# A change to a kernel

A Trainium2 kernel in raw Bass. Each change is traced through the code before it is run; then its result is given, and at the end why.

## The inputs

From the reference program:

~~~python
D_MODEL = 1024
BATCH = 1
SEQ = 512
DEPTH = 2
N_MIXERS = 2
EPS = 1e-6
ATTN_HEADS = 16
ATTN_KV_HEADS = 4
ATTN_HEAD_DIM = D_MODEL // ATTN_HEADS
ATTN_GROUP = ATTN_HEADS // ATTN_KV_HEADS
WINDOW = 128
BLOCK = 128
ROPE_THETA = 500000.0
ROPE_DIM = ATTN_HEAD_DIM // 4
Q_W = ATTN_HEADS * ATTN_HEAD_DIM
KV_W = ATTN_KV_HEADS * ATTN_HEAD_DIM
MEM_LEN = 256
MEM_HEADS = 4
MEM_HEAD_DIM = 128
MEM_W = MEM_HEADS * MEM_HEAD_DIM
LRU_WIDTH = D_MODEL
LRU_BLOCKS = 8
LRU_BLOCK_DIM = LRU_WIDTH // LRU_BLOCKS
LRU_C = 8.0
CONV_WIDTH = 4
CONV_LEFT = (CONV_WIDTH - 1) // 2
ATTN_IN_W = Q_W + 2 * KV_W + MEM_W
LRU_IN_W = 2 * LRU_WIDTH + MEM_W
MIX_OUT_W = Q_W + MEM_W
D_FF = 4 * D_MODEL
NEG = -1e30
GRID_W = 64
WIN_H_MAX = 8
WIN_W = 16
COL_BLOCK = 16
COL_SLAB = 32
NA_HEADS = 8
NA_HEAD_DIM = 64
NA_WIDTH = NA_HEADS * NA_HEAD_DIM
GLA_HEADS = 4
GLA_DK = 64
GLA_DV = 128
GLA_QK_WIDTH = GLA_HEADS * GLA_DK
GLA_V_WIDTH = GLA_HEADS * GLA_DV
GLA_GATE_RANK = 16
GLA_TAU = 16.0
def setup_inputs(seed=0):
    out = dict(first_inputs(seed))
    for name, value in second_inputs(seed + 1).items():
        if name != "x":
            out[name + "_2"] = value
    return out
def setup_inputs(seed=0):
    import zlib
    import numpy as np
    out = dict(_drawn_inputs(seed))
    spreads = {}
    factors = {'mem_norm': 7.019,
     'attn_sinks': 8.0,
     'lru_ba': 36.867,
     'lru_bx': 8.0,
     'ffn1_norm_2': 4.528,
     'na_rpb_2': 3.245,
     'na_gain_2': 16.299,
     'gla_gain_2': 27.004,
     'ffn2_norm_2': 6.389,
     'b_gate_f_2': 2.939,
     'b_gate_b_2': 2.746}
    for name, (base, spread) in spreads.items():
        noise = np.random.default_rng([zlib.crc32(name.encode()), seed]).standard_normal(out[name].shape)
        drawn = base * np.exp(spread * noise) if base else spread * noise
        out[name] = __import__('jax').numpy.asarray(drawn.astype(out[name].dtype))
    for name, factor in factors.items():
        out[name] = (out[name] * factor).astype(out[name].dtype)
    return out
~~~

## The kernel

This version passes the check below. Parts that the changes do not touch are left out, as marked.

~~~python
import itertools
import math
import numpy as np
import concourse.bass as bass
from concourse import mybir
F32 = mybir.dt.float32
F32R = mybir.dt.float32r
I32 = mybir.dt.int32
U8 = mybir.dt.uint8
ALU = mybir.AluOpType
ACT = mybir.ActivationFunctionType
AX_X = mybir.AxisListType.X
P = 128
D = 1024
DT = D // P
S = 512
SB = S // P
# ... lines 18 to 22 left out
WIN_HEADS, WIN_KV, WIN_GROUP, WIN_D = 16, 4, 4, 64
# ... lines 24 to 29 left out
NA_HEADS, NA_D = 8, 64
GLA_HEADS, GLA_DK, GLA_DV = 4, 64, 128
GLA_TAU = 16.0
NEG = -1e30
SLAB_T = 16
# ... lines 35 to 49 left out
    def __init__(self, name, kind, slabs, tiles, blocks, layer=None, group=None, norm=None, next_norm=None, src=None,
                 alpha=None, last=False, tile0=0):
        self.name, self.kind, self.slabs, self.tiles, self.blocks = name, kind, slabs, tiles, blocks
# ... lines 53 to 56 left out
        self.last = last
def plan():
    ph = []
    norm = 0
    for l in range(DEPTH):
        if l == 0:
            ph.append(Phase("in1_0", "proj", 8, 16, 2, norm=norm, layer=0))
            for m in range(DEPTH):
                ph.append(Phase(f"memk{m}", "memory", 2, 16, 2, layer=m))
                ph.append(Phase(f"memv{m}", "memory", 2, 16, 1, layer=m))
            ph.append(Phase("out1_0", "resid", 8, 12, 1, src="mix", alpha=1.0, last=True, next_norm=norm + 1, layer=0))
# ... lines 68 to 102 left out
NORMS = 12
MID = 4
def gained(n):
    return n - (n > MID)
BY_NAME = {_p.name: _p for _p in PHASES}
MEM_SLAB = BY_NAME["memk0"].at["slab"]
MEM_SLABS = 8
IN_TILES = (10, 8, 0, 2, 4, 6, 12, 14)
GATED_TILES = (12, 13, 14, 15, 8, 9, 10, 11, 16, 17, 18, 19, 0, 1, 4, 5, 20, 21, 22, 23, 2, 3, 6, 7)
# ... lines 112 to 119 stand in the diff
PRODUCTS = [(None, None), (0, 0), (0, 1)] + [(s, None) for s in range(1, NSTEP)]
NPROD = len(PRODUCTS)
LAST_OF = [max(j for j, (t, _) in enumerate(PRODUCTS) if t == s) for s in range(NSTEP)]
GLINK = 2
SPREAD = (4, 5, 2, 3)
def level_bank(j, half):
    return 2 * ((2 * j + half + 2 * (j == NPROD - 1)) % 3)
def level_products(H, d):
    if H <= 64:
# ... lines 129 to 132 left out
def program(nc, a, out):
    def sem(name):
        return nc.alloc_semaphore(name)
    base = 16512
    KB = 1024
# ... lines 138 to 143 left out
    w_raw = at("w_raw", [2, SLAB_T * P], F32, o_raw)
    w_hi = at("w_hi", [2, SLAB_T * P], F32R, o_spl)
    w_lo = at("w_lo", [2, SLAB_T * P], F32R, o_spl + 16 * KB)
# ... lines 147 to 158 left out
    mixA_hi = at("mixA_hi", [12, S], F32R, o_big + 32 * KB)
    mixA_lo = at("mixA_lo", [12, S], F32R, o_big + 56 * KB)
# ... lines 161 to 174 left out
    vtok_w = at("vtok_w", [SB, WIN_KV * WIN_D], F32, o_big + 20 * KB)
# ... lines 176 to 195 left out
    nk = at("nk", [4, S], F32, o_big + 56 * KB)
# ... lines 197 to 215 left out
    ident = const("ident", [P])
# ... lines 217 to 225 left out
    tmp = const("tmp", [2, S])
# ... lines 227 to 232 left out
    esink = const("esink", [2, 4])
    rowsum = const("rowsum", [2, 4])
    den = const("den", [4])
    rec = const("rec", [4])
# ... lines 237 to 242 left out
    nsink = const("nsink", [WIN_HEADS])
# ... lines 244 to 248 left out
    gmid = esink[:].rearrange("p u (d f) -> p u d f", d=2)
# ... lines 250 to 252 left out
    mid_sq, mid_ss = tmp[:, 0, :], tmp[:, 1, :]
    ps = nc.alloc_psum_tensor("ps", [P, 8, BANK], F32)
# ... lines 255 to 292 left out
    hid_ready = sem("hid_ready")
    s_ready = sem("s_ready")
    s_read = sem("s_read")
    mx_done = sem("mx_done")
    nm_ready = sem("nm_ready")
    sm_ready = sem("sm_ready")
    exp_done = sem("exp_done")
    esink_done = sem("esink_done")
    pt_psum = sem("pt_psum")
# ... lines 302 to 307 stand in the diff
    ot_hi = sem("ot_hi")
    ot_ready = sem("ot_ready")
    rope_step = sem("rope_step")
    rope_sc = sem("rope_sc")
    rope_in = sem("rope_in")
    rope_t = sem("rope_t")
    rope_u = sem("rope_u")
    rope_done = sem("rope_done")
    vt_psum = sem("vt_psum")
# ... lines 317 to 401 left out
    def window_units():
        us = []
        for pair, half, b in itertools.product(range(2), range(2), range(SB)):
            u = Unit()
            kbs = [k for k in (b - 1, b, b + 1) if 0 <= k < SB]
            u.nk, u.d, u.kind, u.wide, u.nh, u.s_bank = len(kbs), WIN_D, "window", True, 4, 0
            k0 = kbs[0] * P
            heads = [(g, 2 * half + i) for g in range(2) for i in range(2)]
            u.q = [proj[g * WIN_D:(g + 1) * WIN_D, pair * 4 + i, b * P:(b + 1) * P] for g, i in heads]
            u.k = [proj[g * WIN_D:(g + 1) * WIN_D, 8 + pair, k0:k0 + u.nk * P] for g, i in heads]
# ... lines 412 to 424 stand in the diff
        us = []
        q0, nh = ((12, 4), (16, 2))[l]
        hi, lo, t0 = ((mixA_hi, mixA_lo, 8), (mixM_hi, mixM_lo, 0))[l]
        for b, h0 in itertools.product(range(SB), range(0, MEM_HEADS, nh)):
            u = Unit()
            u.nk, u.d, u.kind, u.layer, u.nh = MEM // P, MEM_D, "memory", l, nh
            u.q = [proj[:, q0 + h0 + i, b * P:(b + 1) * P] for i in range(nh)]
            u.k = [mk[l][:, h0 + i, :] for i in range(nh)]
            u.mask, u.scale = None, MEM_D ** -0.5
            u.v = [[mv[l][:, kb, (h0 + i) * MEM_D:(h0 + i + 1) * MEM_D] for i in range(nh)] for kb in range(2)]
            u.s_bank, u.pt_bank, u.o_bank, u.ot_bank = ((0, 4, 2, 3), (4, 5, 6, 6))[l]
            u.wide, u.o_col, u.ot_col = False, 0, 256 * l
            u.last, u.ntile = True, nh
            u.hi = [hi[:, t0 + h0:t0 + h0 + nh, b * P:(b + 1) * P]]
            u.lo = [lo[:, t0 + h0:t0 + h0 + nh, b * P:(b + 1) * P]]
            us.append(u)
        return us
    def near_units(l):
        us = []
        for half in range(2):
            for j in range(NCB):
                c0 = j * CB + NA_OFF[j]
                u = Unit()
                u.nk, u.d, u.kind, u.j, u.half, u.nh, u.s_bank = 2, NA_D, "near", j, half, 4, 0
                u.q, u.k = [], []
                for h in (half * 4 + i for i in NEAR_ORDER):
                    lo = NA_D * (h % 2)
                    u.q.append(nq[lo:lo + NA_D, h // 2, j * P:(j + 1) * P])
                    u.k.append(nk[lo:lo + NA_D, h // 2, :].rearrange("p (r c) -> p r c", c=COLS)
# ... lines 454 to 458 left out
                u.v = [[vtok_n[:, j, kb, (half * 4 + i) * NA_D:(half * 4 + i + 1) * NA_D] for i in NEAR_ORDER]
                       for kb in range(2)]
                u.pt_bank, u.o_bank, u.ot_bank = 2, 4, 5
                u.wide, u.o_col, u.ot_col = False, 0, 0
                u.last, u.ntile, u.nf = half == 1, 4, NCB * l + j
                u.hi = [mixN_hi[:, t, j * P:(j + 1) * P] for t in range(4)]
                u.lo = [mixN_lo[:, j, t, :] for t in range(4)]
                us.append(u)
        return us
    SECTIONS = {"window": window_units() + memory_units(0), "mem1": memory_units(1),
                "near0": near_units(0), "near1": near_units(1)}
    un = fin = 0
    for name, us in SECTIONS.items():
# ... lines 472 to 476 left out
    def score_sb(u):
        if u.n < 2:
            return sc_first[u.n][:]
        rows = sc_n if u.kind == "near" else sc_m if u.kind == "memory" and u.layer else sc
        return rows[:, u.n % 2, :, 0:u.nk * P]
    def turned(u):
        if u.kind == "memory" and u.layer:
            return pt_m[:, u.n % 2].rearrange("p b h k -> p b (h k)")
        return (pt_n if u.kind == "near" else pt)[:, u.n % 2, 0:u.nk, :]
    def turned_ps(u):
        if u.nh == 2:
            return ps[:, u.pt_bank, :].rearrange("p (b c) -> p b c", b=u.nk)
        return ps[:, u.pt_bank:u.pt_bank + u.nk, :]
    def score_ps(u):
        if u.wide:
            return ps[:, 0:4, :].rearrange("p (g b) k -> p g (b k)", g=2)[:, :, 0:2 * u.nk * P]\
                .rearrange("p g (h k) -> p g h k", h=2)
        return ps[:, u.s_bank:u.s_bank + u.nh // 2, :].rearrange("p b (h k) -> p (b h) k", h=2)
# ... lines 495 to 505 left out
        half = len(pieces) // 2
# ... lines 507 to 535 left out
    def _(sp):
# ... lines 537 to 543 left out
        sp.dma_start(ident[:], a["ident"]).then_inc(const_in, 16)
        sp.dma_start(na_mask[:], a["na_mask"]).then_inc(const_in, 16)
        for p in PHASES:
            w = p.tiles * P
            if p.name == "in1_1":
                sp.wait_ge(o_psum, SECTIONS["window"][-1].n + 1)
# ... lines 550 to 568 left out
    def _(pool):
# ... lines 570 to 573 left out
        for step, half in enumerate((4, 2, 1)):
# ... lines 575 to 577 left out
        def rope_halves(n):
# ... lines 579 to 583 left out
            t0 = ROPE_TILES[2 * n]
            for lane in (0, WIN_D):
                for to, src in ((lane, lane + 8), (lane + 8, lane)):
                    pool.dma_start(rope_r[to:to + 8, :, :], proj[src:src + 8, t0:t0 + 2, :]).then_inc(rope_in, 16)
# ... lines 588 to 697 left out
        for p in PHASES:
            if p.name == "out1_1":
                n = gained(MIX_NEXT)
                squares(n, lambda m: pool.wait_ge(evac, 3 * m + half_out(0, 0)), 4)
                for b in range(4):
                    pool.wait_ge(half_sq, b + 1)
                    pool.wait_ge(ssq_ready, 4 + b + DT * n)
                    pool.tensor_tensor(ssq[:], ssq[:], tmp[:, b % 2, :], ALU.add).then_inc(ssq_ready, 1)
# ... lines 706 to 721 left out
    def _(pe):
# ... lines 723 to 789 left out
        def first_out(q, k0, k1):
            s = MEM_SLAB + MEM_SLABS + q
            if k0 == 0:
                pe.wait_ge(lo_done, s + 1)
                if q == 0:
                    pe.wait_ge(evac, EV0 + Q * s)
                    pe.wait_ge(ot_ready, SECTIONS["window"][15].f + 1)
# ... lines 797 to 819 left out
        def near_out(p):
            l, s0 = p.layer - 2, p.at["slab"] + 2
            by_row = dict(j=NCB, r=ROWS)
            pe.wait_ge(ot_ready, SECTIONS[f"near{l}"][-1].f + 1)
# ... lines 824 to 838 left out
        def memory_slab(n):
            s, l, part = MEM_SLAB + n, n // 4, n % 4
# ... lines 841 to 854 left out
            pe.wait_ge(lo_done, MEM_SLAB + 4 * l + 4)
# ... lines 856 to 866 left out
        def scores(u):
            if u.n:
                pe.wait_ge(s_read, u.n)
            if u.kind == "memory" and u.layer == 0:
                pe.wait_ge(evac, EV0 + Q * (MEM_SLAB + 4))
# ... lines 872 to 879 left out
        def turn_probs(u):
            pe.wait_ge(exp_done, u.n + 1)
            if u.kind == "window" and u.nk == 3:
                pe.wait_ge(evac, EV0 + Q * (MEM_SLAB + sum(m < u.n for m in MEM_UNITS)))
            if u.n:
                pe.wait_ge(pt_ready, u.n)
            for kb in range(u.nk):
                for i in range(u.nh):
                    last = pe.transpose(turned_ps(u)[:, kb, i * P:(i + 1) * P],
                                        score_sb(u)[:, i, kb * P:(kb + 1) * P], ident[:])
            last.then_inc(pt_psum, 1)
        def weigh(u):
            pe.wait_ge(pt_ready, u.n + 1)
            if u.n:
                pe.wait_ge(o_ready, u.n)
            for i in range(u.nh):
                for kb in range(u.nk):
# ... lines 897 to 902 stand in the diff
            else:
                pe.wait_ge(o_ready, u.n + 1)
            if u.f:
                pe.wait_ge(ot_ready, u.f)
            for t in range(u.ntile):
                last = pe.transpose(ps[:, u.ot_bank, u.ot_col + t * P:u.ot_col + (t + 1) * P],
                                    out_row(u)[:, t * P:(t + 1) * P], ident[:])
            last.then_inc(ot_psum, 1)
        def attention(us):
            for u in us[:2]:
                if us is not SECTIONS["window"]:
                    scores(u)
            for n, u in enumerate(us):
                turn_probs(u)
                if n + 2 < len(us):
# ... lines 918 to 928 stand in the diff
            turn_out(us[-1])
            first_out(1, 6, 8)
            pe.wait_ge(ot_ready, us[-1].f + 1)
        def half_slab(s, b, bank, ready=None):
            for k in range(DT):
                if ready is not None:
                    pe.wait_ge(xg_ready, ready + k + 1)
                t = (b * DT + k) * P
# ... lines 937 to 941 left out
        def gated(p):
            l, s0 = p.layer - 2, p.at["slab"]
            us = SECTIONS[f"near{l}"]
# ... lines 945 to 954 left out
            def levels(j):
# ... lines 956 to 961 left out
                for half in range(2):
# ... lines 963 to 969 left out
                    heads = [(slice(GLA_DK * n, GLA_DK * (n + 1)), ps[:, level_bank(j, half) + n, :]) for n in range(2)]
                    if j == 0:
                        for b in range(SB):
                            cols = slice(b * P, (b + 1) * P)
                            for rows, to in heads:
                                last = pe.matmul(to[:, cols], gqk[rows, 2 + half, cols], gqk[rows, half, cols],
                                                 start=True, stop=True)
                    else:
                        for c0, s0_, t0, w in level_products(STEPS[s], d):
                            for rows, to in heads:
                                last = pe.matmul(to[:, c0:c0 + w], dec[rows, s % 3, 1, half, s0_:s0_ + P],
                                                 dec[rows, s % 3, 0, half, t0:t0 + w], start=True, stop=True)
                    last.then_inc(a_psum, 1)
            def turn_gated():
                pe.wait_ge(evac, EV0 + Q * (s0 + 6))
                for half in range(2):
                    pe.wait_ge(a_read, places + 2 * (NPROD - 2) + half)
                    for b in range(2):
                        for h in range(4):
                            last = pe.transpose(ps[:, (4, 0)[half] + b, h * P:(h + 1) * P],
                                                gv[:, h, (2 * half + b) * P:(2 * half + b + 1) * P], ident[:])
# ... lines 991 to 1133 left out
        def mixer():
# ... lines 1135 to 1161 left out
            def out(h, part, b, k0=0, k1=4):
# ... lines 1163 to 1165 left out
                if h and b == 0 and part == 0:
                    pe.wait_ge(ot_ready, M1[-1].f + 1)
# ... lines 1168 to 1205 left out
            pe.wait_ge(ot_ready, M1[-1].f + 1)
# ... lines 1207 to 1252 left out
    def _(act):
        def split_high(s, q, w, i=0, stride=0):
            act.wait_ge(slab_in[q], 16 * (s // 2 + 1) + 8 * stride * i)
            if not (isinstance(i, int) and s < 2):
                act.wait_ge(mm_done, Q * (s - 1) + Q * stride * i)
            act.activation(w_hi[:, q, 0:w], w_raw[:, q, 0:w], ACT.Copy).then_inc(hi_done, 1)
        def pick(t, j):
            return t[:, bass.ds(j, 1), :].rearrange("p a s -> p (a s)")
        def each_slab(p, epilogue, first=0, after=None):
            s0, n2 = p.at["slab"], p.slabs // 2
            w = max(p.tiles, p.next_tiles) * P
            def body(i, split):
                for q in range(2):
                    ahead = p.name == "out1_0" and isinstance(i, int) and i == q == 0
                    if ahead:
                        act.wait_ge(slab_in[0], 16 * (s0 // 2 + 2))
                        act.wait_ge(mm_done, Q * (s0 + 1))
                        for n, done in enumerate((out_hi, hi_done)):
                            h = slice(6 * P * n, 6 * P * (n + 1))
                            act.activation(w_hi[:, 0, h], w_raw[:, 0, h], ACT.Copy).then_inc(done, 1)
# ... lines 1273 to 1288 left out
        def epilogue(p):
            s0 = p.at["slab"]
            def relu2(i, q):
                for b in range(2):
                    j = 4 * i + (2 * q + b)
                    act.wait_ge(hval, j + (p.at["hid"] + 1))
                    act.activation(pick(hid_hi, j), tmp[:, b, :], ACT.Copy).then_inc(hid_h, 1)
            def swiglu(i, q):
                j = 2 * i + q
                act.wait_ge(evac, 2 * Q * i + (EV0 + Q * (s0 + q) + 2))
                act.activation(tmp[:, 0, :], tmp[:, 0, :], ACT.Silu).then_inc(silu_done, 1)
                act.wait_ge(hval, j + (p.at["hid"] + 1))
                act.activation(pick(hid_hi, j), tmp[:, 1, :], ACT.Copy).then_inc(hid_h, 1)
            def resid(i, q):
                if not p.last or p.next_norm == NORMS - 1:
                    return
                for b in range(p.blocks):
# ... lines 1306 to 1309 left out
                    act.activation(pick(xg_hi, m), pick(x, m), ACT.Copy, scale=g).then_inc(xg_h, 1)
            def proj_done(i, q):
                if p.name == "in1_0" and 2 * i + q == p.slabs - 1:
                    exponentials(SECTIONS["window"][0], 0)
            return {"relu2": relu2, "swiglu": swiglu, "resid": resid,
                    "proj": proj_done if p.name == "in1_0" else lambda i, q: None}[p.kind]
        def rms(n):
            act.wait_ge(ss_mm, gained(n) + 1)
            act.activation(r_bc[:], ps[:, 7, :], ACT.Sqrt, bias=(eps2_c if n == MID + 1 else eps_c)[:],
                           scale=1.0 / D).then_inc(ss_rt, 1)
            if n == MID + 1:
                act.wait_ge(mid_mm, 1)
                act.activation(sq[:], ps[:, 6, :], ACT.Sqrt, bias=eps_c[:], scale=1.0 / D).then_inc(mid_rt, 1)
        def memory_high():
            for k in range(DT):
                act.wait_ge(mem_g, k + 1)
                act.activation(mem_hi[:, k, :], mem_raw[:, k, :], ACT.Copy).then_inc(mem_h, 1)
        def first_tables(slab):
# ... lines 1328 to 1330 left out
            if slab == 2:
                act.wait_ge(mem_ss, 1)
                act.activation(mem_rms, ps[:, 6, 0:MEM], ACT.Sqrt, bias=eps_c[:], scale=1.0 / D).then_inc(mem_rt, 1)
            if slab == 3:
                memory_high()
            if slab == 1:
                values([vtok_w[:, 2 * n:2 * n + 2, :].rearrange("p b d -> p (b d)") for n in range(2)],
                       NVT["window"])
# ... lines 1339 to 1341 left out
        def exponentials(u, n):
            s_ = score_sb(u)
            act.wait_ge(nm_ready, u.n + 1)
            if n >= 2:
                act.wait_ge(rec_done, u.n - 1)
            for i in range(u.nh):
                last = act.activation(s_[:, i, :], s_[:, i, :], ACT.Exp, bias=nmx[:, u.n % 2, i:i + 1],
                                      accum_out=rowsum[:, u.n % 2, i:i + 1])
            last.then_inc(exp_done, 1)
            if u.kind == "window":
                act.wait_ge(sm_ready, u.n + 1)
                act.activation(esink[:, u.n % 2, :], smx[:, u.n % 2, :], ACT.Exp).then_inc(esink_done, 1)
        def take_turned(u, n):
            act.wait_ge(pt_psum, u.n + 1)
            if n >= 2:
                act.wait_ge(o_psum, u.n - 1)
            act.activation(turned(u), turned_ps(u), ACT.Copy).then_inc(pt_ready, 1)
        def attention(us):
            if us is not SECTIONS["window"]:
                exponentials(us[0], 0)
            for n, u in enumerate(us):
                alone = u.kind == "window" and n not in MEM_UNITS
                if alone:
                    take_turned(u, n)
                if n + 1 < len(us):
# ... lines 1367 to 1372 stand in the diff
        def values(dsts, n0):
            for n, dst in enumerate(dsts):
                act.wait_ge(vt_psum, n0 + n + 1)
                act.activation(dst, ps[:, 4 + n % 2, :], ACT.Copy).then_inc(vt_ready, 1)
        def mixer():
            lam = lam_s
            def split(s):
                split_high(s, s % 2, SLAB_T * P)
            def first_tap(n):
# ... lines 1382 to 1425 left out
            def high(n):
                act.wait_ge(y_done, n + 1)
                act.activation(mixL_hi[:, n, :], l_y[:, n % 2, :], ACT.Copy).then_inc(y_hi, 1)
            def next_high(h, b):
                m = 4 * h + b
                act.wait_ge(evac, half_out(h, b))
                if h:
                    if b >= 2:
                        act.wait_ge(ssq_ready, DT * gained(MIX_NEXT) + 3 + b)
                    act.activation(tmp[:, b % 2, :], x[:, m, :], ACT.Square).then_inc(half_sq, 1)
                act.activation(xg_hi[:, m, :], x[:, m, :], ACT.Copy, scale=v("norm", DT * MIX_NEXT + m)).then_inc(xg_h, 1)
# ... lines 1437 to 1474 left out
        def gated(p):
# ... lines 1476 to 1514 left out
            def weighed(half):
# ... lines 1516 to 1518 left out
                act.activation(gfin[:, h, :], ps[:, h, :], ACT.Copy, scale=v("gla_gain", l)).then_inc(gy_raw, 1)
# ... lines 1520 to 1522 left out
            def turned_values(j):
                act.wait_ge(vt_psum, NVT[f"near{l}"] + j + 1)
                bank = (2, 4)[j % 2]
                act.activation(vtok_n[:, j], ps[:, bank:bank + 2, :], ACT.Copy).then_inc(vt_ready, 1)
            def square(u):
                act.wait_ge(o_ready, u.n + 1)
# ... lines 1529 to 1533 left out
            act.activation(gqk[:, 0:2, :], gqk[:, 0:2, :], ACT.Copy, scale=GLA_DK ** -0.5).then_inc(gprep, 1)
# ... lines 1535 to 1563 left out
            for n, u in enumerate(us):
# ... lines 1565 to 1569 left out
                if n == 1:
                    act.wait_ge(g_out, 2 * (l + 1))
                    act.activation(mixG_hi[:], gfin[:], ACT.Copy).then_inc(gy_hi, 1)
# ... lines 1573 to 1580 left out
        def near_out(p):
            l = p.layer - 2
            for m in range(DT):
                act.wait_ge(evac, EV0 + Q * (p.at["slab"] + 2) + m + 1)
                act.activation(xg_hi[:, m, :], x[:, m, :], ACT.Copy, scale=v("norm", DT * p.next_norm + m)).then_inc(xg_h, 1)
# ... lines 1586 to 1589 left out
        for q in range(2):
            act.wait_ge(x_in[q], 16)
            for m in range(4 * q, 4 * q + 4):
                act.activation(xg_hi[:, m, :], x[:, m, :], ACT.Copy, scale=v("norm", m)).then_inc(xg_h, 1)
            if q == 0:
                act.wait_ge(slab_in[0], 16)
                for n, done in enumerate((first_hi, hi_done)):
                    h = slice(DT * P * n, DT * P * (n + 1))
                    act.activation(w_hi[:, 0, h], w_raw[:, 0, h], ACT.Copy).then_inc(done, 1)
# ... lines 1599 to 1602 left out
        for n, p in enumerate(PHASES):
# ... lines 1604 to 1625 left out
            if p.kind == "swiglu" and p.group == 0 and p.name in ("up2_0_0_0", "up2_1_0_0"):
                act.wait_ge(cw_in, 16 * (int(p.name[4]) + 1))
                act.activation(codew_hi[:], codew_raw[:], ACT.Copy).then_inc(cw_hi_done, 1)
        act.wait_ge(evac, EV0 + Q * TOTAL["slab"])
        act.wait_ge(hid_ready, TOTAL["hid"])
        act.activation(tmp[:, 0, :], x[:, DT - 1, :], ACT.Square).then_inc(end_sq, 1)
        act.wait_ge(ss_mm, gained(NORMS - 1) + 1)
        act.activation(den[:].unsqueeze(2), ps[:, 4:8, 0:1], ACT.Sqrt, bias=eps_c[:], scale=1.0 / D).then_inc(end_rt, 1)
    @blk.vector
    def _(dve):
        def pick(t, j):
            return t[:, bass.ds(j, 1), :].rearrange("p a s -> p (a s)")
        def split_low(s, q, w, i=0, stride=0):
            dve.wait_ge(hi_done, (s + 1) + stride * i)
            dve.tensor_tensor(w_lo[:, q, 0:w], w_raw[:, q, 0:w], w_hi[:, q, 0:w].bitcast(F32), ALU.subtract)\
                .then_inc(lo_done, 1)
# ... lines 1642 to 1661 left out
        def epilogue(p):
# ... lines 1663 to 1681 left out
            def relu2(i, q):
                buffers_free(i, q)
                for b in range(2):
                    block_done(i, q, b)
                    dve.tensor_tensor(tmp[:, b, :], ps[:, 2 * q + b, :], r_bc[:], ALU.mult).then_inc(evac, Q // 2)
# ... lines 1687 to 1695 left out
            def swiglu(i, q):
                j = 2 * i + q
                buffers_free(i, q)
                for b in range(2):
                    block_done(i, q, b)
                    dve.tensor_tensor(tmp[:, b, :], ps[:, 2 * q + b, :], r_bc[:], ALU.mult).then_inc(evac, Q // 2)
                read(i, q, 1)
                dve.wait_ge(silu_done, j + (p.at["swi"] + 1))
                dve.tensor_tensor(tmp[:, 1, :], tmp[:, 0, :], tmp[:, 1, :], ALU.mult).then_inc(hval, 1)
# ... lines 1705 to 1707 left out
            def resid(i, q):
# ... lines 1709 to 1716 left out
                if p.name == "out1_0" and isinstance(i, int) and i == q == 0:
# ... lines 1718 to 1721 left out
                    dve.tensor_tensor(w_lo[:, 0, 6 * P:12 * P], w_raw[:, 0, 6 * P:12 * P],
                                      w_hi[:, 0, 6 * P:12 * P].bitcast(F32), ALU.subtract).then_inc(lo_done, 1)
# ... lines 1724 to 1734 left out
        def rms(n):
            dve.wait_ge(ss_rt, gained(n) + 1)
            dve.reciprocal(r_bc[:], r_bc[:]).then_inc(r_ready, 1)
            dve.wait_ge(r_ready, gained(n) + 1)
        def middle_norm(slab):
            if slab == 1:
                dve.wait_ge(mid_rt, 1)
                dve.reciprocal(sq[:], sq[:]).then_inc(mid_r, 1)
# ... lines 1743 to 1747 left out
        def memory_gains():
            dve.wait_ge(mem_rt, 1)
            dve.reciprocal(mem_rms, mem_rms).then_inc(mem_r, 1)
# ... lines 1751 to 1754 left out
        def memory_low():
            for k in range(DT):
                dve.wait_ge(mem_h, k + 1)
                dve.tensor_tensor(mem_lo[:, k, :], mem_raw[:, k, :], mem_hi[:, k, :].bitcast(F32), ALU.subtract)\
# ... lines 1759 to 1770 left out
        def memory_slab(n):
            s, l, part = MEM_SLAB + n, n // 4, n % 4
# ... lines 1773 to 1781 left out
        def front(u, n):
# ... lines 1783 to 1792 left out
            elif u.mask is not None:
# ... lines 1794 to 1799 left out
            dve.tensor_reduce(mx[:, 0:u.nh], s_, AX_X, ALU.max).then_inc(mx_done, 1)
            dve.wait_ge(mx_done, u.n + 1)
            if n >= 2:
                dve.wait_ge(exp_done, u.n - 1)
                if u.kind == "window":
                    dve.wait_ge(esink_done, u.n - 1)
            if u.kind == "window":
                sinks = nsink[:, u.sink:u.sink + 4]
                dve.scalar_tensor_tensor(out=nmx[:, u.n % 2, :], in0=mx[:], scalar=-1.0, in1=sinks, op0=ALU.mult,
                                         op1=ALU.min).then_inc(nm_ready, 1)
                dve.wait_ge(nm_ready, u.n + 1)
                dve.tensor_tensor(smx[:, u.n % 2, :], nmx[:, u.n % 2, :], sinks, ALU.subtract)\
# ... lines 1812 to 1827 stand in the diff
                              ps[:, u.o_bank, u.o_col:u.o_col + u.nh * u.d].rearrange("p (h d) -> p h d", h=u.nh),
                              rec[:, 0:u.nh].unsqueeze(2).to_broadcast([P, u.nh, u.d]), ALU.mult).then_inc(o_ready, 1)
        def near_var(u):
            dve.wait_ge(nss_done, u.nf + 1)
            dve.tensor_scalar(nvar[:], nss[:], 1.0 / (NA_HEADS * NA_D), EPS, ALU.mult, ALU.add).then_inc(nvar_done, 1)
        def near_scale(u):
            dve.wait_ge(npow_done, u.nf + 1)
            dve.wait_ge(o_ready, u.n + 1)
            dve.tensor_scalar(out_row(u), out_row(u), npow[:], None, ALU.mult).then_inc(on_ready, 1)
        def finish(u, between=None):
            dve.wait_ge(ot_psum, u.f + 1)
            src = ps[:, u.ot_bank, u.ot_col:u.ot_col + u.ntile * P]
            if u.kind == "near":
                parts = [(src[:, t * P:(t + 1) * P], u.hi[t], u.lo[t],
                          v("na_gain", 4 * (u.nf // NCB) + t)) for t in range(4)]
                for s_, hi, lo, g in parts:
                    last = dve.tensor_scalar(hi, s_, g, None, ALU.mult)
                last.then_inc(ot_hi, 1)
                if between is not None:
                    between()
                dve.wait_ge(ot_hi, u.f + 1)
                for s_, hi, lo, g in parts:
                    last = dve.scalar_tensor_tensor(out=lo, in0=s_, scalar=g, in1=hi.bitcast(F32), op0=ALU.mult,
                                                    op1=ALU.subtract)
                last.then_inc(ot_ready, 1)
            else:
                s_ = src.rearrange("p (t q) -> p t q", t=u.ntile)
                dve.tensor_copy(u.hi[0], s_).then_inc(ot_hi, 1)
                dve.wait_ge(ot_hi, u.f + 1)
                dve.tensor_tensor(u.lo[0], s_, u.hi[0].bitcast(F32), ALU.subtract).then_inc(ot_ready, 1)
        def attention(us):
            for n, u in enumerate(us[:2]):
# ... lines 1860 to 1872 stand in the diff
            finish(us[-1])
        rope_n = [0]
        def rope_link(ins):
            rope_n[0] += 1
            ins.then_inc(rope_step, 1)
            dve.wait_ge(rope_step, rope_n[0])
        def rope_angles():
            dve.wait_ge(win_in, 32)
            rope_link(dve.tensor_copy(rope_ang[:], rope_pos[:]))
# ... lines 1882 to 1900 left out
        def rope(n):
# ... lines 1902 to 1905 left out
            dve.tensor_tensor(tmp[:, n % 2, :], rope_r[:, n % 2, :], rope_sin[:], ALU.mult).then_inc(rope_t, 1)
# ... lines 1907 to 1909 left out
            dve.tensor_tensor(tile, tile, tmp[:, n % 2, :], ALU.add).then_inc(rope_done, 1)
        def lam_tables():
# ... lines 1912 to 1920 left out
            link(dve.reciprocal(z, z))
# ... lines 1922 to 1932 left out
        def mixer():
# ... lines 1934 to 1938 left out
            def split(s):
                split_low(s, s % 2, SLAB_T * P)
# ... lines 1941 to 2093 left out
        def gated(p):
# ... lines 2095 to 2121 left out
            def place(j):
                s, d = PRODUCTS[j]
                for half in range(2):
                    dve.wait_ge(a_psum, places + 2 * j + half + 1)
                    bank, heads = level_bank(j, half), slice(2 * half, 2 * half + 2)
# ... lines 2127 to 2146 left out
            def inverse():
                dve.wait_ge(grt_done, l + 1)
                dve.reciprocal(ginv[:], ginv[:]).then_inc(gr_done, 1)
# ... lines 2150 to 2164 left out
            def gate_low():
                dve.wait_ge(gy_hi, l + 1)
                dve.tensor_tensor(mixG_lo[:], gfin[:], mixG_hi[:].bitcast(F32), ALU.subtract).then_inc(gy_ready, 1)
# ... lines 2168 to 2268 left out
        dve.tensor_scalar(nsink[:], v("sinks", 0, WIN_HEADS), -1.0, None, ALU.mult).then_inc(hb_done, 1)
# ... lines 2270 to 2290 left out
        for half, add, done in ((4, 1, 1), (2, 1, 2), (1, DT - 2, 0)):
# ... lines 2292 to 2329 left out
        dve.reciprocal(rec[:], den[:]).then_inc(end_r, 1)
# ... lines 2331 to 2337 left out
def slabs_of(w, order, per_slab, ktiles):
    k, m = w.shape
    t = w.reshape(ktiles, P, m // P, P).transpose(2, 1, 0, 3)[order]
    n = len(order) // per_slab
    t = t.reshape(n, per_slab, P, ktiles * P).transpose(0, 2, 1, 3)
    return np.ascontiguousarray(t.reshape(n, P, per_slab * ktiles * P))
def layout(i):
    f = {k: np.asarray(val) for k, val in i.items()}
    a = {}
    a["x"] = np.ascontiguousarray(f["x"][0].T.reshape(DT, P, S).transpose(1, 0, 2))
    a["mem"] = np.ascontiguousarray(f["mem"][0].T.reshape(DT, P, MEM).transpose(1, 0, 2))
# ... lines 2349 to 2357 left out
    put("norm", np.concatenate([feature_tiles(n) for n in norms + [f["final_norm_2"]]], axis=1))
    put("conv_w", f["lru_conv_w"][0].reshape(CONV, DT, P).transpose(2, 1, 0).reshape(P, DT * CONV))
# ... lines 2360 to 2363 left out
    put("b_gate", np.concatenate([feature_tiles(f[n][l]) for l in range(DEPTH) for n in ("b_gate_f_2", "b_gate_b_2")],
# ... lines 2365 to 2369 left out
    sinks = f["attn_sinks"][0].reshape(2, 2, 2, 2).transpose(0, 2, 1, 3).ravel()
    put("sinks", np.broadcast_to(sinks, (P, WIN_HEADS)))
    freq = np.float32(500000.0) ** (np.float32(-2.0) * np.arange(8, dtype=np.float32) / np.float32(16))
    lane = np.arange(P) % WIN_D
    put("inv_freq", np.where(lane < 8, -freq[lane % 8], np.where(lane < 16, freq[lane % 8], 0)).astype(np.float32)[:, None])
    a["vecs"] = cols
    a["ident"] = np.eye(P, dtype=np.float32)
# ... lines 2377 to 2398 left out
    cw = np.zeros((DEPTH, D, P), np.float32)
    cw[..., 0:16], cw[..., 32:48] = f["w_in_2"][..., 3072:3088], f["w_in_2"][..., 3088:3104]
    a["codew"] = np.ascontiguousarray(cw.reshape(DEPTH, DT, P, P).transpose(0, 2, 1, 3))
    for l in range(DEPTH):
        kv = f["w_mem_kv"][l]
        a[f"memk{l}"] = slabs_of(kv[:, :512], range(4), 2, DT)
        a[f"memv{l}"] = np.ascontiguousarray(kv[:, 512:].reshape(2, 4, P, 512).transpose(0, 2, 1, 3).reshape(2, P, 2048))
    w = f["attn_w_in"][0]
    heads = [h for i_ in range(4) for h in (i_, 4 + i_)] + [h for i_ in range(4) for h in (8 + i_, 12 + i_)]
    wq = w[:, :1024].reshape(D, WIN_HEADS, WIN_D)[:, heads].reshape(D, 1024)
    a["in1_0"] = slabs_of(np.concatenate([wq, w[:, 1024:]], axis=1),
                          [t for t0 in IN_TILES for t in (t0, t0 + 1)], 2, DT)
    tiles = [t for t0 in (0, 2, 8, 4, 10, 6, 12, 14, 16, 18) for t in (t0, t0 + 1)]
    a["in1_1"] = slabs_of(f["lru_w_in"][0], tiles, 2, DT)
    g = np.stack([f["lru_wa"][0, 0], f["lru_wx"][0, 0], f["lru_wa"][0, 1], f["lru_wx"][0, 1]], axis=1)
# ... lines 2414 to 2420 stand in the diff
        for h in range(2):
            a[f"up1_{l}_{h}"] = slabs_of(f["w_up"][l], range(16 * h, 16 * h + 16), 2, DT)
            a[f"down1_{l}_{h}"] = slabs_of(f["w_down"][l][2048 * h:2048 * (h + 1)], range(8), 1, 16)
        for n in range(2):
            wg_, wu, wd = (f[f"ffn{n + 1}_{x}_2"][l] for x in ("wg", "wu", "wd"))
            both = np.concatenate([wg_, wu], axis=1)
            j0 = 0
            for h, nj in enumerate((12, 10)):
                order = [o for j in range(j0, j0 + nj) for o in (j, 22 + j)]
                a[f"up2_{l}_{n}_{h}"] = slabs_of(both, order, 2, DT)
                a[f"down2_{l}_{n}_{h}"] = slabs_of(wd[j0 * P:(j0 + nj) * P], range(8), 1, nj)
                j0 += nj
        w2 = np.ascontiguousarray(f["w_in_2"][l][:, :3072])
        a[f"in2_{l}"] = slabs_of(w2, list(GATED_TILES), 2, DT)
        rows = [f["w_out_2"][l][512:], f["w_out_2"][l][near_feat]]
        a[f"out2_{l}"] = np.concatenate([slabs_of(r, range(4 * h, 4 * h + 4), 4, 4) for r in rows for h in range(2)])
    return a
def kernel(**inputs):
# ... lines 2439 to 2448 left out
    return np.ascontiguousarray(r.results[0]["out_dram"].reshape(D, S).T)[None]
~~~

## The check

Each version is built for the chip and then run in the instruction-level simulator with its race detector on. The run must end, and the outputs must be finite and agree with the reference within bounds. A version can fail by a data race, a semaphore race, a deadlock, NaN or inf, wrong values, a read of memory that it has not written, or a refusal by the build. The simulator fills memory that was never written with NaN and refuses most reads of bytes that still belong to an earlier tile. The race detector takes semaphore waits and drains, with what follows from them, as order. Queue order serves between TensorE's matmuls and transposes, except in the row-tile case below; on another engine it does not order a compute instruction's write after an earlier compute instruction's read, whatever the distance. It also counts as data races, when nothing orders them, two engines on one PSUM bank and 32-partition quadrant, reads included; two matmuls from different row tiles of one tiling mode into one bank and quadrant; and two Pool instructions in which different Q7 cores both read or both write the same 16 partitions, the cores being counted from each operand's start partition. A wait on an engine's compute instruction covers its earlier compute instructions. Most reads of SBUF or PSUM bytes last written under another tensor's name are refused, padding included.

## Change 1, to the kernel above

~~~diff
--- before.py
+++ after.py
@@ -112,8 +112,8 @@
 NEAR_BLOCKS = ((16, 17), (18, 19)) + ((),) * 6
 NEAR_OUT = ((), (), (0,), (1,), (2,), (3,), (4,), (5,))
 ROPE_TILES = (8, 9, 0, 1, 2, 3, 4, 5, 6, 7)
-MEM_UNITS = (0, 3, 7, 8, 11, 12, 15, 16)
-MEM_SPLITS = {1: 2, 6: 3, 9: 4, 10: 5, 12: 6, 13: 7, 16: 8, 17: 9}
+MEM_UNITS = (0, 3, 4, 7, 8, 11, 12, 15)
+MEM_SPLITS = {0: 2, 3: 3, 4: 4, 7: 5, 8: 6, 11: 7, 12: 8, 15: 9}
 OUT_FILL = {17: (0, 0, 4), 18: (0, 4, 8), 19: (1, 0, 4)}
 STEPS = [256, 128] + LEVELS
 NSTEP = len(STEPS)
@@ -302,6 +302,7 @@
     pt_ready = sem("pt_ready")
     o_psum = sem("o_psum")
     den_done = sem("den_done")
+    rec_read = sem("rec_read")
     rec_done = sem("rec_done")
     o_ready = sem("o_ready")
     ot_psum = sem("ot_psum")
@@ -412,13 +413,13 @@
             u.mask = win_mask[:, (kbs[0] - b + 1) * P:(kbs[0] - b + 1 + u.nk) * P]\
                 .unsqueeze(1).to_broadcast([P, 2, u.nk * P])
             u.scale = WIN_D ** -0.5
-            u.v = [[vtok_w[:, kb, (2 * pair + g) * WIN_D:(2 * pair + g + 1) * WIN_D] for g, i in heads] for kb in kbs]
+            u.v = [[vtok_w[:, kb, (2 * pair + g) * WIN_D:(2 * pair + g + 1) * WIN_D] for g in range(2)] for kb in kbs]
             u.sink = (2 * pair + half) * 4
             u.pt_bank, u.o_bank, u.o_col, u.ot_bank, u.ot_col = 4, 7, 0, 7, 256
             u.last, u.ntile = True, 2
-            t0 = 4 * pair + half
-            u.hi = [mixA_hi[:, t0:t0 + 3:2, b * P:(b + 1) * P]]
-            u.lo = [mixA_lo[:, t0:t0 + 3:2, b * P:(b + 1) * P]]
+            t0 = 4 * pair + 2 * half
+            u.hi = mixA_hi[:, t0:t0 + 2, b * P:(b + 1) * P]
+            u.lo = mixA_lo[:, t0:t0 + 2, b * P:(b + 1) * P]
             us.append(u)
         return us
     def memory_units(l):
@@ -897,6 +898,22 @@
                     last = pe.matmul(ps[:, u.o_bank, u.o_col + i * u.d:u.o_col + (i + 1) * u.d],
                                      turned(u)[:, kb, i * P:(i + 1) * P], u.v[kb][i], start=(kb == 0), stop=(kb == u.nk - 1))
             last.then_inc(o_psum, 1)
+        def weigh_window(u):
+            pe.wait_ge(rec_done, u.n + 1)
+            if u.n:
+                pe.wait_ge(o_ready, u.n)
+            for i in range(2):
+                for g in range(2):
+                    h = 2 * g + i
+                    last = pe.matmul(ps[g * WIN_D:(g + 1) * WIN_D, u.ot_bank, u.ot_col + i * P:u.ot_col + (i + 1) * P],
+                                     rec[:, h:h + 1].to_broadcast([P, WIN_D]), ident[:], start=True, stop=True)
+            last.then_inc(ot_psum, 1)
+            pe.wait_ge(pt_ready, u.n + 1)
+            for kb in range(u.nk):
+                for g in range(2):
+                    last = pe.matmul(ps[g * WIN_D:(g + 1) * WIN_D, u.o_bank, u.o_col:u.o_col + 2 * P], u.v[kb][g],
+                                     turned(u)[:, kb, 2 * g * P:2 * (g + 1) * P], start=(kb == 0), stop=(kb == u.nk - 1))
+            last.then_inc(o_psum, 1)
         def turn_out(u):
             if u.kind == "near":
                 pe.wait_ge(on_ready, u.nf + 1)
@@ -918,11 +935,14 @@
                     scores(us[n + 2])
                 if n in OUT_FILL and n + 2 >= len(us):
                     first_out(*OUT_FILL[n])
-                if n and us[n - 1].last:
+                if n and us[n - 1].kind == "memory":
                     turn_out(us[n - 1])
                 if n in MEM_UNITS:
                     memory_slab(MEM_UNITS.index(n))
-                weigh(u)
+                if u.kind == "window":
+                    weigh_window(u)
+                else:
+                    weigh(u)
                 if n in OUT_FILL and n + 2 < len(us):
                     first_out(*OUT_FILL[n])
             first_out(1, 4, 6)
@@ -1367,6 +1387,12 @@
                     exponentials(us[n + 1], n + 1)
                 if not alone:
                     take_turned(u, n)
+                if u.kind == "window":
+                    act.wait_ge(o_psum, u.n + 1)
+                    if n:
+                        act.wait_ge(o_ready, u.n)
+                    act.activation(tmp[:, 1, 0:2 * P], ps[:, u.ot_bank, u.ot_col:u.ot_col + 2 * P], ACT.Copy)\
+                        .then_inc(rec_read, 1)
                 if us is SECTIONS["window"] and n in MEM_SPLITS:
                     split = MEM_SLAB + MEM_SPLITS[n]
                     split_high(split, split % 2, SLAB_T * P)
@@ -1812,16 +1838,25 @@
                     .then_inc(sm_ready, 1)
             else:
                 dve.tensor_scalar(nmx[:, u.n % 2, 0:u.nh], mx[:, 0:u.nh], -1.0, None, ALU.mult).then_inc(nm_ready, 1)
+        def inverse_window(u):
+            dve.wait_ge(exp_done, u.n + 1)
+            dve.wait_ge(esink_done, u.n + 1)
+            dve.tensor_tensor(den[:], rowsum[:, u.n % 2, :], esink[:, u.n % 2, :], ALU.add).then_inc(den_done, 1)
+            dve.wait_ge(den_done, u.n + 1)
+            dve.reciprocal(rec[:], den[:]).then_inc(rec_done, 1)
+        def finish_window(u):
+            dve.wait_ge(rec_read, u.n + 1)
+            dve.wait_ge(o_psum, u.n + 1)
+            o = tmp[:, 0, 0:2 * P]
+            dve.tensor_tensor(o, ps[:, u.o_bank, u.o_col:u.o_col + 2 * P], tmp[:, 1, 0:2 * P], ALU.mult).then_inc(o_ready, 1)
+            dve.wait_ge(o_ready, u.n + 1)
+            o = o.rearrange("p (t q) -> p t q", t=2)
+            dve.tensor_copy(u.hi, o).then_inc(ot_hi, 1)
+            dve.wait_ge(ot_hi, u.f + 1)
+            dve.tensor_tensor(u.lo, o, u.hi.bitcast(F32), ALU.subtract).then_inc(ot_ready, 1)
         def back(u):
             dve.wait_ge(exp_done, u.n + 1)
-            if u.kind == "window":
-                dve.wait_ge(esink_done, u.n + 1)
-                dve.tensor_tensor(den[:], rowsum[:, u.n % 2, :], esink[:, u.n % 2, :], ALU.add)\
-                    .then_inc(den_done, 1)
-                dve.wait_ge(den_done, u.n + 1)
-                dve.reciprocal(rec[:], den[:]).then_inc(rec_done, 1)
-            else:
-                dve.reciprocal(rec[:, 0:u.nh], rowsum[:, u.n % 2, 0:u.nh]).then_inc(rec_done, 1)
+            dve.reciprocal(rec[:, 0:u.nh], rowsum[:, u.n % 2, 0:u.nh]).then_inc(rec_done, 1)
             dve.wait_ge(rec_done, u.n + 1)
             dve.wait_ge(o_psum, u.n + 1)
             dve.tensor_tensor(out_sb(u).rearrange("p (h d) -> p h d", h=u.nh),
@@ -1860,13 +1895,18 @@
                 if us is not SECTIONS["window"]:
                     front(u, n)
             for n, u in enumerate(us):
+                if u.kind == "window":
+                    inverse_window(u)
                 if n + 2 < len(us):
                     front(us[n + 2], n + 2)
                 if us is SECTIONS["window"] and n in MEM_UNITS:
                     memory_slab(MEM_UNITS.index(n))
-                back(u)
-                if n and us[n - 1].last:
-                    finish(us[n - 1])
+                if u.kind == "window":
+                    finish_window(u)
+                else:
+                    back(u)
+                    if n and us[n - 1].kind != "window" and us[n - 1].last:
+                        finish(us[n - 1])
                 if us is SECTIONS["window"] and n in MEM_SPLITS:
                     split = MEM_SLAB + MEM_SPLITS[n]
                     split_low(split, split % 2, SLAB_T * P)
@@ -2414,7 +2454,9 @@
     a["gates"] = np.ascontiguousarray(g.reshape(DT, 4, P, P).transpose(2, 0, 1, 3).reshape(P, DT, 4 * P))
     for l in range(DEPTH):
         if l == 0:
-            a["out1_0"] = slabs_of(f["w_out"][0], range(8), 1, 12)
+            wo = f["w_out"][0]
+            pairs = wo[:1024].reshape(WIN_HEADS, WIN_D, D)[heads].reshape(1024, D)
+            a["out1_0"] = slabs_of(np.concatenate([pairs, wo[1024:]]), range(8), 1, 12)
         else:
             rows = [f["w_out"][1][512 * k:512 * (k + 1)] for k in range(3)]
             a["out1_1"] = np.concatenate([slabs_of(r, range(4 * h, 4 * h + 4), 4, 4) for h in range(2) for r in rows])
~~~

### Trace

1. The diff, hunk by hunk.
 - `MEM_UNITS`: memory slabs now run at units 0,3,4,7,8,11,12,15. `MEM_SPLITS`: splits 2..9 follow the same units (slabs `MEM_SLAB+2..+9`, buffers by parity).
 - New semaphore `rec_read`.
 - `window_units`: `u.v` holds 2 entries per block; `t0 = 4*pair + 2*half`; `hi/lo` are plain access patterns.
 - PE `weigh_window`: reciprocal broadcast into bank 7 columns 256:512, output into columns 0:256, on partition halves.
 - PE `attention`: `turn_out` only after memory units.
 - ACT: copies bank 7 columns 256:512 to `tmp[:,1,0:256]`.
 - DVE: `inverse_window` and `finish_window`; `back` loses its window arm.
 - DVE `attention`: new order.
 - `layout`: rows of `out1_0` are permuted by `heads`.

2. Values. The broadcast matmul gives out[m,q] = sum over p of rec[p,h]*ident[p,q] = rec[q,h], for h=2g+i at columns i*128. The output matmul gives V_g transposed times `turned[:,kb,2g*P:2(g+1)*P]`, which holds heads 2g and 2g+1. Both land with lane g*64+d and column i*128+q, so the product is aligned. For pair 1, half 1, t0=6, covering tiles 6 and 7; their queries sit in `pair*4+i` = 6,7 with lanes g. `heads` lists (8+i_,12+i_) for tile 4+i_, and `wo[...][heads]` uses the same list. `MIX_OUT_W` is 1536 rows, so 12 K tiles remain. Values close.

3. PSUM bits in bank 7. Each g covers two whole quadrants. The reciprocal matmuls each start and stop. For output, kb=0 with `start` on g=0 clears quadrants 0-1, and g=1 clears quadrants 2-3. The second kb therefore finds its own bits set. All contractions start at partition 0, so no different row tiles arise. PE may write PSUM at start partition 64. Closed.

4. Do three engines meet on bank 7? PE at unit n+1 waits `o_ready` n+1 before writing. DVE's multiply was preceded by `dve.wait_ge(rec_read, u.n + 1)`, so ACT's read is covered. ACT reads only after `act.wait_ge(o_psum, u.n + 1)`, when PE has finished. Closed by those three waits.

5. SBUF reuse.
 - `tmp[:,1]`: ACT waits `o_ready` u.n, covering DVE's last read. At unit 0, `o_psum` follows `rec_done` 1, which covers earlier DVE rope work.
 - `tmp[:,0]`: the next multiply overwrites what the low subtraction read. Between them DVE increments and waits `den_done`, a wait that covers the earlier subtraction.
 - `rec`: overwritten only after the prior `o_psum` wait. `rowsum` and `esink`: ACT at n>=2 waits `rec_done` u.n-1. Closed.

6. Counts. Window units add one each to `rec_done`, `ot_psum`, `o_psum`, `o_ready`, `ot_hi`, `ot_ready`. After unit 15 all stand at 16, and memory unit 16 continues: `turn_out` waits `o_ready` 17 and `ot_ready` 16; `finish` waits `ot_psum` 17. DVE at n=16 skips `finish` because us[15] is a window. At n=17..19 it finishes 16..18, then `finish(us[-1])`. PE matches. Closed.

7. The plain attention loop, unit n. ACT's exponentials of n+1 need `nm_ready` n+2, given by DVE in its trip n-1. DVE `inverse_window(n)` needs `exp_done` n+1, given in ACT's trip n-1. ACT's wait on `o_psum` n+1 needs PE's `rec_done` n+1 and `pt_ready` n+1, both earlier. Without memory slabs there is no cycle.

8. Bank 6. A window with nk=3 turns into banks 4,5,6 and waits `evac` for every slab at a unit below it. The new `MEM_UNITS` are exactly b=0 or b=3, all nk=2, using banks 4 and 5. At n=5 the count is 3, for units 0,3,4. Closed.

9. The splits. ACT's `split_high` for s waits `mm_done` Q*(s-1).
 - n=0: split 2 needs slab 0's products, issued by PE at n=0 before `weigh_window(0)`. Fine.
 - n=3: split 3 needs slabs 0 and 1; slab 1 runs at n=3. Fine.
 - n=4: split 4 goes into the buffer of slab 2 and waits Q*(MEM_SLAB+3).
 Is slab 2's buffer finished, and the count reached, at PE's n=4?

10. The value parts. `memv` is cut as `kv[:,512:].reshape(2,4,P,512)`, so slab 2 is the lower half of the contraction and slab 3 the upper half. The value result is 2 token blocks by 512 columns, which is 1024 fp32 columns or two banks. During a window unit scores hold banks 0-3, turned probabilities 4-5 and outputs 7, leaving only bank 6 of 512 columns. One part therefore completes one bank over the whole contraction, needing both slabs. The printed `pe.wait_ge(lo_done, MEM_SLAB + 4 * l + 4)` agrees: it waits for slab 3's split, not for s+1. So part 2 (slab index 2) and part 3 both read the buffers of slabs 2 and 3. The increments of `mm_done` in `memory_slab` are in left-out lines.

11. What did the earlier schedule allow? Old splits 4 and 5 came at n=9 and 10, after parts 2 and 3 at 7 and 8. Old split 8 came at n=16, where PE also issued part 3 of layer 1, after `turn_probs(16)`. ACT at that point held `pt_psum` 17, which does not cover part 3; only `mm_done` >= Q*(MEM_SLAB+7) could protect slab 6's buffer there. That version passes a race detector, so this count must be reached only after part 3's reads of the even slab. Part 2 alone must leave it short, with the remainder added inside part 3.

12. Apply that at n=4 in the new version. ACT's split 4 waits `mm_done` Q*(MEM_SLAB+3), which needs part 3. PE issues `memory_slab(3)` at n=7, after `turn_probs(7)`, which waits `exp_done` 8. ACT has issued exponentials only through unit 5 and stands in the split of trip 4. PE passes unit 5 at most as far as `pt_ready`, then stops. DVE waits too, for `hi_done` of split 4. Nothing advances: a cycle ACT -> PE part 3 -> ACT exponentials.

13. Could it be otherwise? If part 2 completed the count by itself, split 4 would overwrite `w_hi` slot 0 at n=4 while part 3 at n=7 still needs slab 2's weights, and results would be wrong instead. Only if part 3 never touches slab 2 would the schedule hold, and step 10's bank count speaks against that. Split 8 at n=12 against part 3 at n=15 has the same shape.

14. Weighing. The new window arithmetic, bank 7 sharing and counts all close. The memory split schedule does not: it moves split 4 ahead of the second value part. The passing schedule's protection at unit 16 points to a count that includes part 3, so the first failure is expected as a standstill at window unit 4. The left-out increments leave some doubt.

Verdict before the run: it deadlocks (chance of passing: 27 in 100).

### Result

The version deadlocked.

~~~text
DeadlockException: Deadlock detected!
simulate(): machine quiescent with 8 timeline(s) still parked — deadlock:
  Core 0: PE waits for DVE, DVE waits for ACT, ACT waits for PE.
  The program has branches, so an instruction said to be still to come may never run.
  Core 0: PE is stuck at I-2431 (EventSemaphore, just before kernel.py:908): rec_done (Sem153) is 5 and must be >= 6. DVE I-13965 (Reciprocal, kernel.py:1846) would add 1, but comes 3 instructions after I-13960, where DVE is stuck; 38 more instructions would add to it.
  Core 0: DVE is stuck at I-13960 (TensorTensor, kernel.py:1666): hi_done (Sem110) is 12 and must be >= 13. ACT I-11277 (Activation, kernel.py:1278) would add 1, but ACT is stuck at it; 105 more instructions would add to it.
  Core 0: ACT is stuck at I-11277 (Activation, kernel.py:1278): mm_done (Sem112) is 40 and must be >= 44. PE I-2506 (Matmult, kernel.py:861) would add 4, but comes 66 instructions after I-2431, where PE is stuck; 229 more instructions would add to it.
  Core 0: SP is stuck at I-229 (DMACopy, kernel.py:563): lo_done (Sem111) is 12 and must be >= 13. DVE I-13960 (TensorTensor, kernel.py:1666) would add 1, but DVE is stuck at it; 115 more instructions would add to it.
  Core 0: PL is stuck at I-1135 (TensorTensor, kernel.py:598): evac (Sem113) is 52 and must be >= 76. DVE I-14027 (TensorCopy, kernel.py:1807) would add 4, but comes 40 instructions after I-13960, where DVE is stuck; 210 more instructions would add to it.
~~~

## Trying a fix

Step 12 found it. ACT's split 4 needs `mm_done` 44 but has 40; PE in `weigh_window(5)` needs `rec_done` 6 but has 5; DVE waits for `hi_done` 13. Splits 4 and 8 must follow part 3 at units 7 and 15; later splits shift, keeping 7 at unit 11.

~~~diff
--- before.py
+++ after.py
@@ -114,5 +114,5 @@
 ROPE_TILES = (8, 9, 0, 1, 2, 3, 4, 5, 6, 7)
 MEM_UNITS = (0, 3, 4, 7, 8, 11, 12, 15)
-MEM_SPLITS = {0: 2, 3: 3, 4: 4, 7: 5, 8: 6, 11: 7, 12: 8, 15: 9}
+MEM_SPLITS = {0: 2, 3: 3, 7: 4, 8: 5, 9: 6, 11: 7, 15: 8, 16: 9}
 OUT_FILL = {17: (0, 0, 4), 18: (0, 4, 8), 19: (1, 0, 4)}
 STEPS = [256, 128] + LEVELS
~~~

At units 7 and 15 PE issues part 3 before `weigh_window`, so ACT's later splits 4 and 8 find their counts. Split 4 precedes slab 4 at unit 8; 5 and 6 precede units 11 and 12; 7 precedes part 2 at unit 12, which likely waits for it. Split 9 comes before `first_out(1, 0, 4)`. The order stays ascending. The remaining risk is a race or aliasing in left-out lines or in the untested bank 7 code. Chance of passing: 85 in 100.

The patched version passed the check.

The run confirms the new order of splits and shows no race or wrong value; the patched version was not run on a chip. The patch cures the cycle, keeping `MEM_UNITS` and giving up the early places of splits 4, 5, 6, 8 and 9. Moving 8 was not tested alone. That part 2 "likely waits" for split 7 rests on the printed `pe.wait_ge(lo_done, MEM_SLAB + 4 * l + 4)`, which asks for that split at `l` = 1. "Untested bank 7 code" is false: the first run had passed `weigh_window(4)`.

## Why change 1 failed

Engines run their queues in order, so a refill must not wait for a count whose last increment lies, on another engine, behind a wait that only work coming after that refill can meet. The rule comes from the code and the message: no wait in this cycle can be met. Before the change splits 4 and 8 stood at 9 and 16, with part 3 at 8 and 16. A chip would hang as well (not run).

The trace in hindsight. Steps 11 and 12 decided it, by inferring that the `mm_done` count needs part 3.

Step 12's cycle, "ACT -> PE part 3 -> ACT exponentials", is in the code, but PE met another one first. The reported cycle passes through DVE, at the wait of `weigh_window(5)` for `rec_done` 6.

Steps 10 and 11 rested on left-out increments. The result settles step 13's doubt about part 2: it had been issued, and the count was still short. The second clash named there, split 8 at 12 against part 3 at 15, is absent from the patched version, where both are at 15; no run met that clash by itself.

To carry over. When buffer refills are moved to earlier trips of a loop shared by several engines, find which later consumer completes the count each refill waits for. Check that neither this consumer nor the work queued before it on its engine needs anything that waits for the refill or is queued behind such a wait.
